# A change to a kernel

A Trainium2 kernel in Tile. Each change is traced through the code before it is run; then its result is given, and at the end why.

## The inputs

From the reference program:

~~~python
D_MODEL = 1024
BATCH = 1
SEQ = 512
DEPTH = 2
N_EVEN = (DEPTH + 1) // 2
N_ODD = DEPTH // 2
ATTN_HEADS = 4
QK_DIM = 64
V_DIM = 2 * QK_DIM
ATTN_WIDTH = ATTN_HEADS * V_DIM
Q_BLOCK = 128
LRU_WIDTH = D_MODEL // 2
LRU_HEADS = 4
LRU_HEAD_DIM = LRU_WIDTH // LRU_HEADS
CONV_WIDTH = 4
LRU_C = 8.0
LRU_MIN_RAD = 0.9
LRU_MAX_RAD = 0.999
Q_COLS = ATTN_HEADS * 2 * QK_DIM
K_COLS = ATTN_HEADS * 2 * QK_DIM
V_COLS = ATTN_WIDTH
IN_COLS = Q_COLS + K_COLS + V_COLS + 2 * LRU_WIDTH
MIX_WIDTH = ATTN_WIDTH + LRU_WIDTH
FOURIER_GROUPS = 4
FOURIER_GROUP_DIM = D_MODEL // FOURIER_GROUPS
D_FF = -(-8 * D_MODEL // (3 * 256)) * 256
EPS = 1e-6
kernel_name = 'hybrid_diffattn_rglru_fnet_encoder'
_drawn_inputs = setup_inputs
def setup_inputs(seed: int = 0) -> dict:
    key = jax.random.key(seed)
    ks = jax.random.split(key, 24)
    f32 = jnp.float32
    D = D_MODEL
    nrm = lambda k, shape, s: jax.random.normal(k, shape, f32) * s
    gain = lambda k, shape: 1.0 + 0.05 * jax.random.normal(k, shape, f32)
    rad2 = jax.random.uniform(ks[20], (N_EVEN, 2, LRU_WIDTH), f32,
                              LRU_MIN_RAD ** 2, LRU_MAX_RAD ** 2)
    a0 = jnp.sqrt(rad2)
    return {
        'x': jax.random.normal(ks[0], (BATCH, SEQ, D), f32),
        'ln_mix_pre': gain(ks[1], (DEPTH, D)),
        'ln_mix_post': gain(ks[2], (DEPTH, D)),
        'ln_ffn_pre': gain(ks[3], (DEPTH, D)),
        'ln_ffn_post': gain(ks[4], (DEPTH, D)),
        'w_in': nrm(ks[5], (N_EVEN, D, IN_COLS), D ** -0.5),
        'w_mix_out': nrm(ks[6], (N_EVEN, MIX_WIDTH, D), MIX_WIDTH ** -0.5),
        'lambda_q1': nrm(ks[7], (N_EVEN, QK_DIM), 0.1),
        'lambda_k1': nrm(ks[8], (N_EVEN, QK_DIM), 0.1),
        'lambda_q2': nrm(ks[9], (N_EVEN, QK_DIM), 0.1),
        'lambda_k2': nrm(ks[10], (N_EVEN, QK_DIM), 0.1),
        'attn_subln': gain(ks[11], (N_EVEN, V_DIM)),
        'conv_w': nrm(ks[12], (N_EVEN, CONV_WIDTH, LRU_WIDTH), CONV_WIDTH ** -0.5),
        'conv_b': nrm(ks[13], (N_EVEN, LRU_WIDTH), 0.01),
        'lru_w_a': nrm(ks[14], (N_EVEN, 2, LRU_HEADS, LRU_HEAD_DIM, LRU_HEAD_DIM), LRU_HEAD_DIM ** -0.5),
        'lru_b_a': nrm(ks[15], (N_EVEN, 2, LRU_WIDTH), 0.01),
        'lru_w_i': nrm(ks[16], (N_EVEN, 2, LRU_HEADS, LRU_HEAD_DIM, LRU_HEAD_DIM), LRU_HEAD_DIM ** -0.5),
        'lru_b_i': nrm(ks[17], (N_EVEN, 2, LRU_WIDTH), 0.01),
        'lru_lambda': jnp.log(a0) - jnp.log1p(-a0),
        'w_fourier_out': nrm(ks[18], (N_ODD, D, D), D ** -0.5),
        'w_ffn_gate': nrm(ks[19], (DEPTH, D, D_FF), D ** -0.5),
        'w_ffn_up': nrm(ks[21], (DEPTH, D, D_FF), D ** -0.5),
        'w_ffn_down': nrm(ks[22], (DEPTH, D_FF, D), D_FF ** -0.5),
    }
def setup_inputs(seed=0):
    import zlib
    import numpy as np
    out = dict(_drawn_inputs(seed))
    spreads = {}
    factors = {'lambda_q2': 5.371,
     'lambda_k2': 26.618,
     'lru_b_a': 51.938,
     'lru_b_i': 31.575,
     'lambda_q1': 64.0,
     'lambda_k1': 64.0}
    for name, (base, spread) in spreads.items():
        noise = np.random.default_rng([zlib.crc32(name.encode()), seed]).standard_normal(out[name].shape)
        drawn = base * np.exp(spread * noise) if base else spread * noise
        out[name] = __import__('jax').numpy.asarray(drawn.astype(out[name].dtype))
    for name, factor in factors.items():
        out[name] = (out[name] * factor).astype(out[name].dtype)
    return out
~~~

## The kernel

This version passes the check below. Lines that stand in the diff are not repeated here, as marked.

~~~python
import math
from contextlib import ExitStack
import numpy as np
import concourse.bass as bass
import concourse.tile as tile
from concourse import mybir
from concourse._compat import with_exitstack
from concourse.masks import make_identity
F32 = mybir.dt.float32
F32R = mybir.dt.float32r
AF = mybir.ActivationFunctionType
ALU = mybir.AluOpType
AX = mybir.AxisListType
P = 128
D = 1024
S = 512
NT = S // P
KD = D // P
DFF = 2816
NF = DFF // P
HEADS = 4
QK = 64
# ... lines 23 to 30 stand in the diff
    ctx: ExitStack,
    tc: tile.TileContext,
    x, ln_mix_pre, ln_mix_post, ln_ffn_pre, ln_ffn_post, w_in, w_mix_out,
    lambda_q1, lambda_k1, lambda_q2, lambda_k2, attn_subln, conv_w, conv_b,
    lru_w_a, lru_b_a, lru_w_i, lru_b_i, lru_lambda, w_fourier_out,
    w_ffn_gate, w_ffn_up, w_ffn_down, alibi, dft_pos, dft_ch,
    out,
):
    nc = tc.nc
    V, A, G, T = nc.vector, nc.scalar, nc.gpsimd, nc.tensor
    const = ctx.enter_context(tc.tile_pool(name="const", bufs=1))
# ... lines 42 to 59 stand in the diff
        return small.tile([P, n], F32, name=nm(name), tag=f"sm{n}")
    def f(ap):
        return ap.bitcast(F32)
    sets = {"name": None, "prev": [], "cur": []}
    def act(out_, in_, func, name, **kw):
        ins = A.activation(out_, in_, func, **kw)
        if sets["name"] != name:
            sets.update(name=name, prev=sets["cur"], cur=[])
        for b in sets["prev"]:
            tc.add_manual_dep(
                ins.ins, b.name,
                mybir.DependencyInfo(mybir.DependencyClass.NoSync, mybir.DependencyReason.DATA),
                reason="table order",
# ... lines 73 to 84 stand in the diff
        T.matmul(ps, lhsT=l[1], rhs=r[0], start=False, stop=stop)
    def gbc(ap, l, name, eng=G):
        g = gpool.tile([P, D], F32, name=nm(name), tag="g")
        eng.dma_start(g, ap[l:l + 1, :].broadcast_to([P, D]))
        return g
    xt = [xpool.tile([P, D], F32, name=f"x{t}", tag=f"x{t}") for t in range(NT)]
    def load_x(t):
# ... lines 92 to 109 stand in the diff
            units.append(unit_cols(w_ffn_gate[l], u * 256))
            units.append(unit_cols(w_ffn_up[l], u * 256))
        for u in range(NF // 2):
            units.append(unit_rows(w_ffn_down[l], u * 256))
    ffn_units(0)
    for u in range(4):
        units.append(unit_rows(w_fourier_out, u * 256))
    ffn_units(1)
    prepped = {}
    emitted = [0]
    consumed = [0]
    def prep_one():
        i = emitted[0]
        if i >= len(units):
            return
        emitted[0] += 1
        kind, ap = units[i]
        halves = []
        for h in range(2):
            raw = raws.tile([P, 1024], F32, name=nm("raw"), tag="raw")
            if kind == "c":
                nc.sync.dma_start(raw.rearrange("p (k c) -> p k c", c=256), ap[:, 4 * h:4 * h + 4, :])
            elif kind == "r":
                nc.sync.dma_start(raw, ap[:, h, :])
# ... lines 134 to 141 stand in the diff
    def next_unit(ahead=3):
        i = consumed[0]
        consumed[0] += 1
        while emitted[0] <= i + ahead and emitted[0] < len(units):
            prep_one()
        return prepped.pop(i)
    def wcol(unit, kt, c0, n):
        hi, lo = unit[kt // 4]
        o = (kt % 4) * 256 + c0
        return hi[:, o:o + n], lo[:, o:o + n]
    ident = const.tile([P, P], F32, name="ident")
    make_identity(nc, ident)
    mhalf = const.tile([P, 4], F32, name="mhalf")
    V.memset(mhalf, -0.5)
    def inv_sqrt(m):
        r = sm("r")
        G.tensor_tensor(out=r, in0=m, in1=mhalf[:, 0:1], op=ALU.pow)
        return r
    def inv_rms(ssa, ssb, n):
        m0, m = sm("m"), sm("m")
        V.tensor_scalar(out=m0, in0=ssa, scalar1=n * EPS, scalar2=None, op0=ALU.add)
        V.tensor_scalar(out=m, in0=ssb, scalar1=m0, scalar2=1.0 / n, op0=ALU.add, op1=ALU.mult)
        return inv_sqrt(m)
    def pre_stats(t, junk):
        ss = [sm("ss"), sm("ss")]
        for h in range(2):
            A.activation(junk[h], xt[t][:, h * S:(h + 1) * S], AF.Square, accum_out=ss[h])
        return inv_rms(ss[0], ss[1], D)
    hn = {}
    def new_hn():
        hn["hi"] = hpool.tile([P, KD, S], F32R, name=nm("hnhi"), tag="hnhi")
        hn["lo"] = hpool.tile([P, KD, S], F32R, name=nm("hnlo"), tag="hnlo")
    def hns(kt, c0=0, n=S):
# ... lines 175 to 181 stand in the diff
            V.scalar_tensor_tensor(out=xs_[h], in0=xt[t][:, sl], scalar=r, in1=g[:, sl], op0=ALU.mult, op1=ALU.mult)
        xn[t] = xs_
    def turn_x(t):
        for h, xh in enumerate(xn.pop(t)):
            pt = bank("pT")
            for k in range(4):
                T.transpose(pt[:, k * P:(k + 1) * P], xh[:, k * P:(k + 1) * P], ident)
            dst = slice(t * P, (t + 1) * P)
# ... lines 190 to 196 stand in the diff
        r = inv_rms(ss[0], ss[1], D)
        for h in range(2):
            sl = slice(h * S, (h + 1) * S)
# ... lines 200 to 206 stand in the diff
        ls = {}
        def w_of(i):
# ... lines 209 to 223 stand in the diff
        for t in range(NT):
            for h in range(2):
                for i in range(nk - tail, nk):
                    mm3(ps[t][h], [a[:, t * P:(t + 1) * P] for a in ls[i]],
                        [b[:, h * S:(h + 1) * S] for b in ws[i]], i == 0, i == nk - 1)
                if late and t >= 2 and h == 0:
                    late(t - 2)
            finish(t, ps[t])
        if late:
            deferred.extend((lambda: late(2), lambda: late(3)))
    deferred = []
    def col_tiles(unit_list, consume, halves):
        if halves:
            pss = [bank("pc") for _ in unit_list]
            for h in range(2):
                for (u, c), ps in zip(unit_list, pss):
                    for kt in range(KD):
                        mm3(ps[:, h * 256:(h + 1) * 256], wcol(u, kt, c, P), hns(kt, h * 256, 256), kt == 0, kt == KD - 1)
                    if deferred and (h == 1 or c == P):
                        deferred.pop(0)()
            for i, ps in enumerate(pss):
                consume(i, ps)
        else:
            for i, (u, c) in enumerate(unit_list):
                ps = bank("pc")
# ... lines 249 to 265 stand in the diff
    V.memset(vrows, 0.0)
    for name, ap in (
        ("cw", conv_w[0].rearrange("k (c p) -> (k c) p", p=P)),
        ("cb", conv_b[0].rearrange("(c p) -> c p", p=P)),
        ("ba", lru_b_a[0].rearrange("d (c p) -> (d c) p", p=P)),
        ("bi", lru_b_i[0].rearrange("d (c p) -> (d c) p", p=P)),
        ("lamv", lru_lambda[0].rearrange("d (c p) -> (d c) p", p=P)),
        ("subg", attn_subln[0].rearrange("(c p) -> c p", p=P)),
        ("g1", ln_mix_pre[1].rearrange("(c p) -> c p", p=P)),
    ):
        n = ap.shape[0]
        nc.sync.dma_start(vrows[row0:row0 + n, :], ap)
        vecs[name] = (row0, n)
        row0 += n
    lv = const.tile([P, 4, QK], F32, name="lv")
    for n, ap in enumerate((lambda_q1, lambda_k1, lambda_q2, lambda_k2)):
        nc.sync.dma_start(lv[:, n, :], ap[0:1, :].broadcast_to([P, QK]))
    uxr = [next_unit(), next_unit()]
    xc, xcs = [None] * 4, [None] * 4
    vcols = const.tile([P, P], F32, name="vcols")
    cw, cb, ba, bi, lamv, subg, g1 = (vcols[:, r:r + n] for r, n in vecs.values())
    def turn_vecs():
# ... lines 288 to 312 stand in the diff
        V.tensor_tensor(out=lj, in0=lv[:, 2 * m, :], in1=lv[:, 2 * m + 1, :], op=ALU.mult)
        V.reduce_sum(out=lam2[:, m:m + 1], in_=lj, axis=AX.X)
    elam = const.tile([P, 2], F32, name="elam")
    act(elam, lam2, AF.Exp, "exp")
    nlam = const.tile([P, 1], F32, name="nlam")
    V.scalar_tensor_tensor(out=nlam, in0=elam[:, 0:1], scalar=LAM_INIT, in1=elam[:, 1:2], op0=ALU.add, op1=ALU.subtract)
    V.tensor_scalar(out=nlam, in0=nlam, scalar1=-1.0, scalar2=None, op0=ALU.mult)
    subg2 = const.tile([P, 1], F32, name="subg2")
    V.tensor_scalar(out=subg2, in0=subg, scalar1=1.0 - LAM_INIT, scalar2=None, op0=ALU.mult)
    n8 = [const.tile([P, 8], F32, name=f"n8_{i}") for i in range(6)]
    V.tensor_scalar(out=n8[0], in0=lamv, scalar1=-1.0, scalar2=None, op0=ALU.mult)
    V.tensor_tensor(out=n8[1], in0=lamv, in1=n8[0], op=ALU.max)
    act(n8[2], n8[1], AF.Exp, "exp", scale=-1.0)
    V.tensor_scalar(out=n8[3], in0=n8[2], scalar1=2.0, scalar2=None, op0=ALU.add)
    V.reciprocal(n8[3], n8[3])
    V.tensor_tensor(out=n8[3], in0=n8[2], in1=n8[3], op=ALU.mult)
    V.tensor_tensor(out=n8[4], in0=n8[3], in1=n8[3], op=ALU.mult)
    V.memset(n8[5], 2.0 / 19.0)
    for k in (17, 15, 13, 11, 9, 7, 5, 3, 1):
        V.tensor_tensor(out=n8[5], in0=n8[5], in1=n8[4], op=ALU.mult)
        V.tensor_scalar(out=n8[5], in0=n8[5], scalar1=2.0 / k, scalar2=None, op0=ALU.add)
    V.tensor_tensor(out=n8[5], in0=n8[5], in1=n8[3], op=ALU.mult)
    V.tensor_scalar(out=n8[0], in0=n8[0], scalar1=0.0, scalar2=None, op0=ALU.max)
    V.tensor_tensor(out=n8[5], in0=n8[5], in1=n8[0], op=ALU.add)
    cl = const.tile([P, 8], F32, name="cl")
# ... lines 338 to 365 stand in the diff
        V.tensor_scalar(out=r, in0=th, scalar1=1.0, scalar2=None, op0=ALU.add)
        V.scalar_tensor_tensor(out=th, in0=th, scalar=2.0, in1=th, op0=ALU.add, op1=ALU.mult)
        lru_ac[d, c] = (r, th, ix)
    hsum = [None] * 4
    def lru_root(d, c):
        a_, q, ix = lru_ac[d, c]
        act(q, q, AF.Sqrt, "sqrt", scale=-1.0)
        G.tensor_tensor(out=ix, in0=ix, in1=q, op=ALU.mult)
    def lru_scan(d, c):
        a_, q, u = lru_ac.pop((d, c))
        if d == 0:
            V.tensor_tensor_scan(out=u, data0=a_, data1=u, initial=0.0, op0=ALU.mult, op1=ALU.add)
            hsum[c] = u
        else:
            V.tensor_tensor_scan(out=u[:, ::-1], data0=a_[:, ::-1], data1=u[:, ::-1], initial=0.0, op0=ALU.mult, op1=ALU.add)
# ... lines 381 to 556 stand in the diff
        V.scalar_tensor_tensor(out=lo, in0=xt[t], scalar=r, in1=f(hi), op0=ALU.mult, op1=ALU.subtract)
        xs[t] = (hi, lo)
    first = [True]
    def after0(t):
        if first[0]:
            first[0] = False
            new_hn()
        pre_norm_tok(t)
# ... lines 565 to 579 stand in the diff
        o = (kt * 2 + z) * 256 + c * P
        return [w[:, o:o + P] for w in chT]
    uts, ups = [None] * 8, {}
    def pos_dft(c, ks):
        if c not in ups:
            ups[c] = bank("put")
# ... lines 586 to 592 stand in the diff
    for c in range(6):
        pos_dft(c, (0, 1, 2))
    for c in range(6):
        pos_dft(c, (3,))
    for c in (6, 7):
        pos_dft(c, (0, 1, 2, 3))
    fT = [None] * 8
    for grp in range(4):
        ut = uts[2 * grp:2 * grp + 2]
        for i in range(2):
            pe, po = bank("pe"), bank("po")
            for kt in range(2):
# ... lines 605 to 626 stand in the diff
_INS = ['x', 'ln_mix_pre', 'ln_mix_post', 'ln_ffn_pre', 'ln_ffn_post', 'w_in', 'w_mix_out',
        'lambda_q1', 'lambda_k1', 'lambda_q2', 'lambda_k2', 'attn_subln', 'conv_w', 'conv_b',
        'lru_w_a', 'lru_b_a', 'lru_w_i', 'lru_b_i', 'lru_lambda', 'w_fourier_out',
        'w_ffn_gate', 'w_ffn_up', 'w_ffn_down']
_SQUEEZE = {'x', 'w_in', 'w_mix_out', 'lru_w_a', 'lru_w_i', 'w_fourier_out'}
def _parts(a):
    def r12(v):
        m, e = np.frexp(v)
        return np.ldexp(np.rint(m * 4096.0) / 4096.0, e)
    hi = r12(a)
    lo = r12(a - hi)
    return np.stack([hi, lo]).astype(np.float32)
def _constants():
    p = np.arange(P)[:, None]
    u = np.arange(896)[None, :]
    slopes = 2.0 ** (-8.0 * np.arange(1, HEADS + 1) / HEADS)
    alibi = (-math.sqrt(QK) * slopes[:, None, None] * np.abs(p - (u - 384))).astype(np.float32)
    s = np.arange(S)
    ang = 2.0 * np.pi * ((s[:, None] * s[None, :]) % S) / S
    pos = np.empty((S, S))
    pos[:, :256] = np.cos(ang[:, :256])
    pos[:, 256] = np.cos(ang[:, 256])
    pos[:, 257:] = np.sin(ang[:, 1:256])
    pos /= math.sqrt(S)
    c = np.arange(256)
    angc = 2.0 * np.pi * ((c[:, None] * c[None, :]) % 256) / 256
    chm = np.stack([np.cos(angc), np.sin(angc)]) / 16.0
    chm = chm.reshape(2, 2, P, 256).transpose(2, 1, 0, 3).reshape(P, 1024)
    return {'alibi': alibi, 'dft_pos': _parts(pos), 'dft_ch': _parts(chm)}
def kernel(**inputs):
    import concourse.bacc as _bacc
    import concourse.tile as _tile
    from concourse.bass_utils import run_bass_kernel_spmd as _run
    nc = _bacc.Bacc("TRN2", target_bir_lowering=False, num_devices=1)
    arrays, args = {}, []
    given = {}
    for name in _INS:
        a = np.ascontiguousarray(inputs[name])
        if name in _SQUEEZE:
            a = a.reshape(a.shape[1:])
        given[name] = a
    given.update(_constants())
    for name, a in given.items():
        arrays[f"in_{name}_dram"] = a
        args.append(nc.dram_tensor(f"in_{name}_dram", a.shape, mybir.dt.from_np(a.dtype), kind="ExternalInput").ap())
    args.append(nc.dram_tensor("out_0_dram", (S, D), F32, kind="ExternalOutput").ap())
    with _tile.TileContext(nc) as tc:
        encoder_kernel(tc, *args)
    r = _run(nc, [arrays], core_ids=[0])
    return r.results[0]["out_0_dram"].reshape(1, S, D)
~~~

## The check

Each version is built for the chip and then run in the instruction-level simulator with its race detector on. The run must end, and the outputs must be finite and agree with the reference within bounds. A version can fail by a data race, a semaphore race, a deadlock, NaN or inf, wrong values, a read of memory that it has not written, or a refusal by the build. The simulator fills memory that was never written with NaN and refuses most reads of bytes that still belong to an earlier tile. Tile gives a tile its slot at its first write; tiles of one tag take their slots in the order in which the code first writes them, while other ready work may be reordered; a deadlock over slots is found when the kernel is built. The race detector takes semaphore waits and drains, with what follows from them, as order. Queue order serves between TensorE's matmuls and transposes, except in the row-tile case below; on another engine it does not order a compute instruction's write after an earlier compute instruction's read, whatever the distance. It also counts as data races, when nothing orders them, two engines on one PSUM bank and 32-partition quadrant, reads included; two matmuls from different row tiles of one tiling mode into one bank and quadrant; and two Pool instructions in which different Q7 cores both read or both write the same 16 partitions, the cores being counted from each operand's start partition. A wait on an engine's compute instruction covers its earlier compute instructions. Most reads of SBUF or PSUM bytes last written under another tensor's name are refused, padding included.

## Change 1, to the kernel above

~~~diff
--- before.py
+++ after.py
@@ -23,8 +23,7 @@
 EPS = 1e-6
 LAM_INIT = 0.2
 LRU_C = 8.0
-NSLOT = 33
-NW4 = 16
+NTILE = 33
 NRAW = 3
 @with_exitstack
 def encoder_kernel(
@@ -42,18 +41,19 @@
     xpool = ctx.enter_context(tc.tile_pool(name="xpool", bufs=1))
     hpool = ctx.enter_context(tc.tile_pool(name="hpool", bufs=1))
     gpool = ctx.enter_context(tc.tile_pool(name="gpool", bufs=2))
-    opool = ctx.enter_context(tc.tile_pool(name="opool", bufs=3))
     raws = ctx.enter_context(tc.tile_pool(name="raws", bufs=NRAW))
-    w4 = ctx.enter_context(tc.tile_pool(name="w4", bufs=NW4))
-    slots = ctx.enter_context(tc.tile_pool(name="slots", bufs=NSLOT))
+    tiles = ctx.enter_context(tc.tile_pool(name="tiles", bufs=NTILE))
     small = ctx.enter_context(tc.tile_pool(name="small", bufs=8))
     psum = ctx.enter_context(tc.tile_pool(name="psum", bufs=8, space=bass.MemoryType.PSUM))
     uid = [0]
     def nm(s):
         uid[0] += 1
         return f"{s}_{uid[0]}"
-    def slot(name, dtype=F32):
-        return slots.tile([P, S], dtype, name=nm(name), tag="s")
+    def tile1k(name, dtype=F32):
+        return tiles.tile([P, 1024], dtype, name=nm(name), tag="t")
+    def pair(name, dtype=F32):
+        t_ = tile1k(name, dtype)
+        return t_[:, 0:S], t_[:, S:2 * S]
     def bank(name):
         return psum.tile([P, S], F32, name=nm(name), tag="ps")
     def sm(name, n=1):
@@ -73,12 +73,9 @@
             )
         sets["cur"].append(ins.ins)
         return ins
-    def split(hi, lo, src, hi_eng="act"):
-        if hi_eng == "act":
-            A.copy(hi, src)
-        else:
-            V.tensor_copy(hi, src)
-        V.tensor_tensor(out=lo, in0=src, in1=f(hi), op=ALU.subtract)
+    def split(hi, lo, src, lo_eng=V):
+        A.copy(hi, src)
+        lo_eng.tensor_tensor(out=lo, in0=src, in1=f(hi), op=ALU.subtract)
     def mm3(ps, l, r, start, stop):
         T.matmul(ps, lhsT=l[0], rhs=r[0], start=start, stop=False)
         T.matmul(ps, lhsT=l[0], rhs=r[1], start=False, stop=False)
@@ -92,18 +89,17 @@
         nc.sync.dma_start(xt[t], x[t * P:(t + 1) * P, :])
     load_x(0)
     g_pre0 = gbc(ln_mix_pre, 0, "gpre", nc.sync)
-    load_x(1)
     units = []
     def unit_cols(ap, c0):
         return ("c", ap[:, c0:c0 + 256].rearrange("(kt p) f -> p kt f", p=P))
     def unit_rows(ap, r0):
         return ("r", ap[r0:r0 + 256, :].rearrange("(kt p) f -> p kt f", p=P))
-    for u in (6, 7, 4, 5, "lru", 0, 2, 1, 3, 8, 9):
+    for u in (4, 5, 6, 7, "lru", 0, 2, 1, 3, 8, 9):
         if u == "lru":
             units.append(("l", None))
         else:
             units.append(unit_cols(w_in, u * 256))
-    for u in (0, 2, 1, 3):
+    for u in (0, 2, 3, 1):
         units.append(unit_rows(w_mix_out, u * 256))
     def ffn_units(l):
         for u in range(NF // 2):
@@ -134,8 +130,7 @@
             else:
                 nc.sync.dma_start(raw.rearrange("p (dh j) -> p dh j", j=P),
                                   (lru_w_a, lru_w_i)[h].rearrange("d h i j -> i (d h) j"))
-            hi = w4.tile([P, 1024], F32R, name=nm("whi"), tag="w4")
-            lo = w4.tile([P, 1024], F32R, name=nm("wlo"), tag="w4")
+            hi, lo = tile1k("whi", F32R), tile1k("wlo", F32R)
             split(hi, lo, raw)
             halves.append((hi, lo))
         prepped[i] = halves
@@ -175,7 +170,7 @@
         return hn["hi"][:, kt, c0:c0 + n], hn["lo"][:, kt, c0:c0 + n]
     xn = {}
     def pre_norm(t, g):
-        xs_ = [slot("xn"), slot("xn")]
+        xs_ = pair("xn")
         r = pre_stats(t, xs_)
         for h in range(2):
             sl = slice(h * S, (h + 1) * S)
@@ -190,7 +185,7 @@
             pv = pt.rearrange("p (k c) -> p k c", c=P)
             split(hn["hi"][:, h * 4:h * 4 + 4, dst], hn["lo"][:, h * 4:h * 4 + 4, dst], pv)
     def post_norm(t, ps, g):
-        ys = [slot("y"), slot("y")]
+        ys = pair("y")
         ss = [sm("ss"), sm("ss")]
         for h in range(2):
             A.activation(ys[h], ps[h], AF.Square, accum_out=ss[h])
@@ -200,7 +195,7 @@
             y = ys[h]
             V.scalar_tensor_tensor(out=y, in0=ps[h], scalar=r, in1=g[:, sl], op0=ALU.mult, op1=ALU.mult)
             (G, V)[h].tensor_tensor(out=xt[t][:, sl], in0=xt[t][:, sl], in1=y, op=ALU.add)
-    def proj_tok(ks, lhs, tail, finish, late=None, hook=None):
+    def proj_tok(ks, lhs, chunk, tail, finish, late=None, hook=None):
         ps = [[bank("pj"), bank("pj")] for _ in range(NT)]
         nk = len(ks)
         ws = {}
@@ -209,15 +204,17 @@
             if i not in ws:
                 ws[i], ws[i + 1] = next_unit(3 if i + 2 < nk else 2)
             return ws[i]
-        for i in range(nk - tail):
-            w = w_of(i)
-            l = lhs(ks[i])
+        for i0 in range(0, nk - tail, chunk):
             for t in range(NT):
-                for h in range(2):
-                    mm3(ps[t][h], [a[:, t * P:(t + 1) * P] for a in l],
-                        [b[:, h * S:(h + 1) * S] for b in w], i == 0, False)
+                for i in range(i0, i0 + chunk):
+                    w = w_of(i)
+                    if i not in ls:
+                        ls[i] = lhs(ks[i])
+                    for h in range(2):
+                        mm3(ps[t][h], [a[:, t * P:(t + 1) * P] for a in ls[i]],
+                            [b[:, h * S:(h + 1) * S] for b in w], i == 0, False)
             if hook:
-                hook(i)
+                hook(i0)
         for i in range(nk - tail, nk):
             w_of(i)
             ls[i] = lhs(ks[i])
@@ -249,17 +246,34 @@
                 for kt in range(KD):
                     mm3(ps, wcol(u, kt, c, P), hns(kt), kt == 0, kt == KD - 1)
                 consume(i, ps)
+    vs = []
+    def make_v(t):
+        ps = bank("pv")
+        for j in range(2):
+            for kt in range(KD):
+                mm3(ps[:, j * 256:(j + 1) * 256], hns(kt, t * P, P), wcol(uv[j], kt, 0, 256), kt == 0, kt == KD - 1)
+        hl = pair("v", F32R)
+        split(*hl, ps)
+        vs.append(hl)
     new_hn()
-    for t in range(2):
+    pre_norm(0, g_pre0)
+    turn_x(0)
+    prep_one()
+    load_x(1)
+    pre_norm(1, g_pre0)
+    prep_one()
+    load_x(2)
+    load_x(3)
+    uv = [next_unit(0), next_unit(0)]
+    make_v(0)
+    turn_x(1)
+    for t in range(2, NT):
         pre_norm(t, g_pre0)
-        turn_x(t)
+    make_v(1)
     prep_one()
     for t in range(2, NT):
-        load_x(t)
-    prep_one()
-    for t in range(2, NT):
-        pre_norm(t, g_pre0)
-        deferred.append(lambda t=t: turn_x(t))
+        turn_x(t)
+        make_v(t)
     vecs = {}
     row0 = 0
     vrows = const.tile([P, P], F32, name="vrows")
@@ -288,25 +302,21 @@
         pvec = bank("pvec")
         T.transpose(pvec[:, 0:P], vrows, ident)
         V.tensor_copy(vcols, pvec[:, 0:P])
-    deferred.append(turn_vecs)
-    vs = []
-    def make_v(t):
-        ps = bank("pv")
-        for j in range(2):
-            for kt in range(KD):
-                mm3(ps[:, j * 256:(j + 1) * 256], hns(kt, t * P, P), wcol(uv[j], kt, 0, 256), kt == 0, kt == KD - 1)
-        hi, lo = slot("vhi", F32R), slot("vlo", F32R)
-        split(hi, lo, ps)
-        vs.append((hi, lo))
     def take_xr(c, ps):
-        y = slot("xc")
+        y = tile1k("xc")[:, 0:S]
         A.activation(y, ps, AF.Identity, bias=cb[:, c:c + 1], scale=cw[:, 8 + c:9 + c])
         for k, (o, i_) in ((0, (slice(2, S), slice(0, S - 2))), (1, (slice(1, S), slice(0, S - 1))), (3, (slice(0, S - 1), slice(1, S)))):
             V.scalar_tensor_tensor(out=y[:, o], in0=ps[:, i_], scalar=cw[:, k * 4 + c:k * 4 + c + 1], in1=y[:, o], op0=ALU.mult, op1=ALU.add)
-        hi, lo = slot("xchi", F32R), slot("xclo", F32R)
-        split(hi, lo, y)
-        xc[c], xcs[c] = y, (hi, lo)
-    col_tiles([(uxr[0], 0), (uxr[0], P), (uxr[1], 0), (uxr[1], P)], take_xr, True)
+        xc[c], xcs[c] = y, pair("xcs", F32R)
+        split(*xcs[c], y)
+    def make_xr(c):
+        ps = bank("pxr")
+        for kt in range(KD):
+            mm3(ps, wcol(uxr[c // 2], kt, (c % 2) * P, P), hns(kt), kt == 0, kt == KD - 1)
+        take_xr(c, ps)
+    turn_vecs()
+    make_xr(0)
+    make_xr(1)
     lam2 = const.tile([P, 2], F32, name="lam2")
     lj = const.tile([P, QK], F32, name="lj")
     for m in range(2):
@@ -338,28 +348,26 @@
     clh = const.tile([P, 8], F32, name="clh")
     V.tensor_scalar(out=cl, in0=n8[5], scalar1=-LRU_C, scalar2=None, op0=ALU.mult)
     V.tensor_scalar(out=clh, in0=cl, scalar1=0.5, scalar2=None, op0=ALU.mult)
-    uv = [next_unit(), next_unit()]
-    make_v(0)
-    make_v(1)
     ulru = next_unit()
     gates = {}
-    for c in range(4):
+    def make_gates(c):
         for d in range(2):
-            g2 = []
-            for a_, b_ in ((0, ba), (1, bi)):
+            g2 = pair("gate")
+            for n, b_ in enumerate((ba, bi)):
                 ps = bank("pg")
                 o = (d * 4 + c) * P
-                mm3(ps, [w[:, o:o + P] for w in ulru[a_]], xcs[c], True, True)
-                y = slot("gate")
-                act(y, ps, AF.Sigmoid, "sigmoid", bias=b_[:, d * 4 + c:d * 4 + c + 1])
-                g2.append(y)
+                mm3(ps, [w[:, o:o + P] for w in ulru[n]], xcs[c], True, True)
+                act(g2[n], ps, AF.Sigmoid, "sigmoid", bias=b_[:, d * 4 + c:d * 4 + c + 1])
             G.tensor_tensor(out=g2[1], in0=g2[1], in1=xc[c], op=ALU.mult)
             gates[d, c] = g2
     lru_ac = {}
+    thp = {}
     def lru_decay(d, c):
         r, ix = gates[d, c]
+        if d == 0:
+            thp[c] = pair("th")
         j = d * 4 + c
-        th = slot("th")
+        th = thp[c][d]
         act(th, r, AF.Tanh, "exp", scale=clh[:, j:j + 1])
         act(r, r, AF.Exp, "exp", scale=cl[:, j:j + 1])
         V.scalar_tensor_tensor(out=th, in0=r, scalar=1.0, in1=th, op0=ALU.add, op1=ALU.mult)
@@ -381,176 +389,183 @@
             G.tensor_tensor(out=hsum[c], in0=hsum[c], in1=u, op=ALU.add)
     qks = {}
     bias = {}
-    attn_units = {}
-    def proj_qk(h):
-        b = w4.tile([P, 1024], F32, name=nm("bias"), tag="w4")
-        G.dma_start(b[:, 0:896], alibi[h])
-        bias[h] = b
-        if h % 2 == 0:
-            attn_units[h] = attn_units[h + 1] = (next_unit(), next_unit())
-        qk = []
-        for u in attn_units[h]:
-            ps = bank("pqk")
-            for kt in range(KD):
-                mm3(ps, wcol(u, kt, (h % 2) * P, P), hns(kt), kt == 0, kt == KD - 1)
-                if kt == KD // 2 - 1:
-                    yield
-            hi, lo = slot("qkhi", F32R), slot("qklo", F32R)
-            split(hi, lo, ps)
-            qk.append((hi, lo))
-            qks[h] = qk
-            yield
+    def proj_qk(h0):
+        qh = {}
+        for z in range(2):
+            u = next_unit(2)
+            for h in (h0, h0 + 1):
+                if z == 0:
+                    bias[h] = tile1k("bias")
+                    G.dma_start(bias[h][:, 0:896], alibi[h])
+                ps = bank("pqk")
+                for kt in range(KD):
+                    mm3(ps, wcol(u, kt, (h - h0) * P, P), hns(kt), kt == 0, kt == KD - 1)
+                    if kt == KD // 2 - 1:
+                        yield
+                qh[z, h] = pair("qk", F32R)
+                split(*qh[z, h], ps)
+                if z == 1:
+                    qks[h] = (qh[0, h], qh[1, h])
+                yield
     probs = {}
+    sums = {}
     def scores(h, t):
         q_, k_ = qks[h]
-        pr, sums = [], sm("sums", 2)
+        pr = pair("p")
+        if t == 0:
+            sums[h] = sm("sums", 8)
+        s_ = sums[h]
         for m in range(2):
             sl = slice(m * QK, (m + 1) * QK)
             ps = bank("psc")
             mm3(ps, [a[sl, t * P:(t + 1) * P] for a in q_], [a[sl, :] for a in k_], True, True)
-            p_ = slot("p")
             mx = sm("mx")
-            V.tensor_tensor_reduce(out=p_, in0=ps, in1=bias[h][:, 384 - t * P:384 - t * P + S],
+            V.tensor_tensor_reduce(out=pr[m], in0=ps, in1=bias[h][:, 384 - t * P:384 - t * P + S],
                                    op0=ALU.add, op1=ALU.max, scale=1.0 / math.sqrt(QK), scalar=-3.0e38, accum_out=mx)
             V.tensor_scalar(out=mx, in0=mx, scalar1=-1.0, scalar2=None, op0=ALU.mult)
-            act(p_, p_, AF.Exp, "exp", bias=mx, accum_out=sums[:, m:m + 1])
-            pr.append(p_)
-        V.reciprocal(sums, sums)
+            act(pr[m], pr[m], AF.Exp, "exp", bias=mx, accum_out=s_[:, m * NT + t:m * NT + t + 1])
         c1 = sm("c1")
-        V.tensor_tensor(out=c1, in0=sums[:, 1:2], in1=nlam, op=ALU.mult)
-        A.activation(pr[1], pr[1], AF.Copy, scale=c1)
-        V.scalar_tensor_tensor(out=pr[0], in0=pr[0], scalar=sums[:, 0:1], in1=pr[1], op0=ALU.mult, op1=ALU.add)
+        V.reciprocal(c1, s_[:, NT + t:NT + t + 1])
+        V.scalar_tensor_tensor(out=c1, in0=c1, scalar=nlam, in1=s_[:, t:t + 1], op0=ALU.mult, op1=ALU.mult)
+        V.scalar_tensor_tensor(out=pr[0], in0=pr[1], scalar=c1, in1=pr[0], op0=ALU.mult, op1=ALU.add)
         probs[h, t] = pr[0]
-    aTs = {}
+    aT = {}
     def turn(h, t):
         a_ = probs.pop((h, t))
+        if t % 2 == 0:
+            aT[h] = [tile1k("aT", F32R).rearrange("p (k q) -> p k q", q=2 * P) for _ in range(2)]
         pT = bank("paT")
         for kt in range(4):
             T.transpose(pT[:, kt * P:(kt + 1) * P], a_[:, kt * P:(kt + 1) * P], ident)
-        hi, lo = slot("aThi", F32R), slot("aTlo", F32R)
-        split(hi, lo, pT)
-        aTs[h, t] = (hi, lo)
+        split(*[a[:, :, (t % 2) * P:(t % 2 + 1) * P] for a in aT[h]], pT.rearrange("p (k q) -> p k q", q=P))
+    poT, oT, pos_, on = {}, {}, {}, {}
+    def av(h, j):
+        if j == 0:
+            poT[h] = bank("poT")
+        for kt in range(4):
+            mm3(poT[h][:, j * 256:(j + 1) * 256], [b[:, h * P:(h + 1) * P] for b in vs[kt]], [a[:, kt, :] for a in aT[h]], kt == 0, kt == 3)
+        if j == 1:
+            oT[h] = pair("oT")
+            A.copy(oT[h][0], poT[h])
+    def norm_o(h):
+        po = bank("po")
+        for t in range(NT):
+            T.transpose(po[:, t * P:(t + 1) * P], oT[h][0][:, t * P:(t + 1) * P], ident)
+        o = oT[h][1]
+        A.activation(o, po, AF.Square)
+        m = sm("m4", 4)
+        V.reduce_sum(out=m, in_=o.rearrange("p (t d) -> p t d", d=P), axis=AX.X)
+        s2 = sm("s2", 4)
+        V.scalar_tensor_tensor(out=s2, in0=sums[h][:, 0:NT], scalar=P * EPS, in1=sums[h][:, 0:NT], op0=ALU.mult, op1=ALU.mult)
+        V.tensor_tensor(out=m, in0=m, in1=s2, op=ALU.add)
+        V.tensor_scalar(out=m, in0=m, scalar1=1.0 / P, scalar2=None, op0=ALU.mult)
+        r = sm("r4", 4)
+        G.tensor_tensor(out=r, in0=m, in1=mhalf, op=ALU.pow)
+        for t in range(NT):
+            A.activation(o[:, t * P:(t + 1) * P], po[:, t * P:(t + 1) * P], AF.Copy, scale=r[:, t:t + 1])
+        on[h] = o
     mixT = [None] * 8
-    oT = {}
-    def av(h, t):
-        a_ = aTs.pop((h, t))
-        ps = bank("pav")[:, 0:P]
-        for kt in range(4):
-            mm3(ps, [b[:, kt * P:(kt + 1) * P] for b in a_], [b[:, h * P:(h + 1) * P] for b in vs[kt]], kt == 0, kt == 3)
-        o = opool.tile([P, 2 * P], F32, name=nm("o"), tag="o")
-        ss, m = sm("ss"), sm("m")
-        A.activation(o[:, P:2 * P], ps, AF.Square, accum_out=ss)
-        V.tensor_scalar(out=m, in0=ss, scalar1=1.0 / P, scalar2=EPS, op0=ALU.mult, op1=ALU.add)
-        A.activation(o[:, 0:P], ps, AF.Copy, scale=inv_sqrt(m))
-        oT[h, t] = o
-    poT = {}
-    def turn_o(h, t):
-        if t == 0:
-            poT[h] = bank("poT")
-        pT = poT[h]
-        T.transpose(pT[:, t * P:(t + 1) * P], oT.pop((h, t))[:, 0:P], ident)
-        if t == NT - 1:
-            hi, lo = slot("mxhi", F32R), slot("mxlo", F32R)
-            A.activation(hi, pT, AF.Copy, scale=subg2)
-            V.scalar_tensor_tensor(out=lo, in0=pT, scalar=subg2, in1=f(hi), op0=ALU.mult, op1=ALU.subtract)
-            mixT[h] = (hi, lo)
-    def take_yg(c, ps):
-        y = slot("gelu")
-        act(y, ps, AF.Gelu_apprx_tanh, "gelu")
-        V.tensor_tensor(out=y, in0=y, in1=hsum[c], op=ALU.mult)
-        hi, lo = slot("mxhi", F32R), slot("mxlo", F32R)
-        split(hi, lo, y)
-        mixT[4 + c] = (hi, lo)
-    def proj_yg(cs):
-        for c in cs:
+    def turn_o(h):
+        pT = bank("pmT")
+        for t in range(NT):
+            T.transpose(pT[:, t * P:(t + 1) * P], on[h][:, t * P:(t + 1) * P], ident)
+        hi, lo = mixT[h] = pair("mx", F32R)
+        A.activation(hi, pT, AF.Copy, scale=subg2)
+        V.scalar_tensor_tensor(out=lo, in0=pT, scalar=subg2, in1=f(hi), op0=ALU.mult, op1=ALU.subtract)
+    yg = [None] * 4
+    ygp = [None] * 2
+    def proj_yg():
+        for c in range(4):
             if c % 2 == 0:
-                attn_units["yg"] = next_unit()
+                u = next_unit(2)
+                ygp[c // 2] = pair("yg")
             ps = bank("pyg")
             for kt in range(KD):
-                mm3(ps, wcol(attn_units["yg"], kt, (c % 2) * P, P), hns(kt), kt == 0, kt == KD - 1)
+                mm3(ps, wcol(u, kt, (c % 2) * P, P), hns(kt), kt == 0, kt == KD - 1)
                 if kt == KD // 2 - 1:
                     yield
+            if c < 3:
+                A.copy(ygp[c // 2][c % 2], ps)
+                ps = ygp[c // 2][c % 2]
             yg[c] = ps
             yield
-    yg = {}
+    def take_yg(c):
+        y = ygp[c // 2][c % 2]
+        act(y, yg[c], AF.Gelu_apprx_tanh, "gelu")
+        V.tensor_tensor(out=y, in0=y, in1=hsum[c], op=ALU.mult)
+        mixT[4 + c] = pair("mx", F32R)
+        split(*mixT[4 + c], y)
+    fill = proj_qk(0)
+    make_xr(2)
+    make_gates(0)
+    make_xr(3)
+    make_gates(1)
+    next(fill)
+    make_gates(2)
+    next(fill)
+    make_gates(3)
     lru = [(d, c) for c in range(4) for d in range(2)]
     for dc in lru:
         lru_decay(*dc)
-    make_v(2)
-    make_v(3)
-    for _ in proj_qk(0):
+    for _ in fill:
         pass
     for dc in lru:
         lru_root(*dc)
     steps = [(h, t) for h in range(HEADS) for t in range(NT)]
-    for i in range(len(steps) + 4):
-        if i < len(steps):
-            h, t = steps[i]
-            if t == 0:
-                fill = proj_qk(h + 1) if h + 1 < HEADS else proj_yg((0, 1))
-            scores(h, t)
-            next(fill)
-            if h + 1 == HEADS and t == NT - 1:
-                fill = proj_yg((2, 3))
-        else:
+    n = len(steps)
+    for i in range(n + 5):
+        if i < n:
+            scores(*steps[i])
+            if i % 8 == 0:
+                fill = proj_qk(2) if i == 0 else proj_yg()
             next(fill)
         if 2 * i < len(lru):
             lru_scan(*lru[2 * i])
             lru_scan(*lru[2 * i + 1])
-        if 0 <= i - 1 < len(steps):
+        if 0 <= i - 2 < n and steps[i - 2][1] % 2:
+            av(steps[i - 2][0], steps[i - 2][1] // 2)
+        if 0 <= i - 1 < n:
             turn(*steps[i - 1])
-        if 0 <= i - 2 < len(steps):
-            av(*steps[i - 2])
-        if 0 <= i - 4:
-            turn_o(*steps[i - 4])
-        if i == len(steps):
-            take_yg(0, yg[0])
-            take_yg(1, yg[1])
-    take_yg(2, yg[2])
-    take_yg(3, yg[3])
-    def take_yg(c, ps):
-        y = slot("gelu")
-        act(y, ps, AF.Gelu_apprx_tanh, "gelu")
-        V.tensor_tensor(out=y, in0=y, in1=hsum[c], op=ALU.mult)
-        hi, lo = slot("mxhi", F32R), slot("mxlo", F32R)
-        split(hi, lo, y)
-        mixT[4 + c] = (hi, lo)
+        if 0 <= i - 3 < n and steps[i - 3][1] == NT - 1:
+            norm_o(steps[i - 3][0])
+        if 0 <= i - 5 < n and steps[i - 5][1] == NT - 1:
+            turn_o(steps[i - 5][0])
+        if i == n:
+            for c in range(4):
+                take_yg(c)
     def ffn(l, after, hook=None):
         gated = [None] * NF
-        sig = {}
         def consume(i, ps, u):
             fc = 2 * u + (i % 2)
             if i < 2:
-                y = slot("sig")
-                act(y, ps, AF.Silu, "silu")
-                sig[fc] = y
+                if i == 0:
+                    gated[fc], gated[fc + 1] = pair("gated")
+                act(gated[fc], ps, AF.Silu, "silu")
             else:
-                y = sig.pop(fc)
-                V.tensor_tensor(out=y, in0=y, in1=ps, op=ALU.mult)
-                gated[fc] = y
+                V.tensor_tensor(out=gated[fc], in0=gated[fc], in1=ps, op=ALU.mult)
         for u in range(NF // 2):
             ug = next_unit(3 if u else 1)
             uu = next_unit(3 if u else 0)
             col_tiles([(ug, 0), (ug, P), (uu, 0), (uu, P)], lambda i, ps, u=u: consume(i, ps, u), u == 0)
         g = gbc(ln_ffn_post, l, "gpost")
         def lhs(k):
-            hi, lo = slot("ghi", F32R), slot("glo", F32R)
-            split(hi, lo, gated[k])
-            return hi, lo
+            hl = pair("gs", F32R)
+            split(*hl, gated[k])
+            return hl
         def finish(t, ps):
             post_norm(t, ps, g)
             after(t)
-        proj_tok(range(NF), lhs, 4, finish, hook=hook)
+        proj_tok(range(NF), lhs, 2, 4, finish, hook=hook)
     g_post0 = gbc(ln_mix_post, 0, "gpost")
     g_fpre0 = gbc(ln_ffn_pre, 0, "gpre")
     new_hn()
     def fin0(t, ps):
         post_norm(t, ps, g_post0)
         pre_norm(t, g_fpre0)
-    proj_tok((0, 1, 4, 5, 2, 3, 6, 7), lambda k: mixT[k], 4, fin0, turn_x)
+    proj_tok((0, 1, 4, 5, 6, 7, 2, 3), lambda k: mixT[k], 4, 4, fin0, turn_x)
     xs = [None] * NT
     def pre_norm_tok(t):
-        r = pre_stats(t, [slot("junk"), slot("junk")])
+        r = pre_stats(t, pair("junk"))
         hi = hn["hi"][:, 2 * t:2 * t + 2, :].rearrange("p a b -> p (a b)")
         lo = hn["lo"][:, 2 * t:2 * t + 2, :].rearrange("p a b -> p (a b)")
         A.activation(hi, xt[t], AF.Copy, scale=r)
@@ -565,15 +580,15 @@
     posT = []
     def load_dft(i):
         if 8 <= i < 12:
-            k = i - 8
-            hi, lo = slot("poshi", F32R), slot("poslo", F32R)
-            G.dma_start(hi, dft_pos[0, k * P:(k + 1) * P, :])
-            G.dma_start(lo, dft_pos[1, k * P:(k + 1) * P, :])
-            posT.append((hi, lo))
+            for k in (i - 8, i - 7):
+                hi, lo = pair("pos", F32R)
+                G.dma_start(hi, dft_pos[0, k * P:(k + 1) * P, :])
+                G.dma_start(lo, dft_pos[1, k * P:(k + 1) * P, :])
+                posT.append((hi, lo))
     ffn(0, after0, load_dft)
     chT = []
     for n in range(2):
-        w = w4.tile([P, 1024], F32R, name=nm("ch"), tag="w4")
+        w = tile1k("ch", F32R)
         G.dma_start(w, dft_ch[n])
         chT.append(w)
     def ch(kt, z, c):
@@ -586,7 +601,7 @@
         for k in ks:
             mm3(ups[c], [a[:, c * P:(c + 1) * P] for a in xs[k]], posT[k], k == 0, k == 3)
         if ks[-1] == 3:
-            hi, lo = slot("uhi", F32R), slot("ulo", F32R)
+            hi, lo = pair("u", F32R)
             A.activation(hi, ups[c], AF.Copy, scale=g1[:, c:c + 1])
             V.scalar_tensor_tensor(out=lo, in0=ups[c], scalar=g1[:, c:c + 1], in1=f(hi), op0=ALU.mult, op1=ALU.subtract)
             uts[c] = (hi, lo)
@@ -605,22 +620,20 @@
                 mm3(pe[:, 0:258], ch(kt, 0, i), [a[:, 0:258] for a in ut[kt]], kt == 0, kt == 1)
             for kt in range(2):
                 mm3(po[:, 0:256], ch(kt, 1, i), [a[:, 256:512] for a in ut[kt]], kt == 0, kt == 1)
-            e = slot("e")
+            e, y = pair("e")
             A.copy(e[:, 0:258], pe[:, 0:258])
-            y = slot("fy")
             V.tensor_copy(y[:, 0:257:256], e[:, 0:257:256])
             V.tensor_tensor(out=y[:, 1:256], in0=e[:, 1:256], in1=po[:, 1:256], op=ALU.subtract)
             V.tensor_tensor(out=y[:, 511:256:-1], in0=e[:, 1:256], in1=po[:, 1:256], op=ALU.add)
-            hi, lo = slot("fhi", F32R), slot("flo", F32R)
-            split(hi, lo, y)
-            fT[2 * grp + i] = (hi, lo)
+            fT[2 * grp + i] = pair("f", F32R)
+            split(*fT[2 * grp + i], y)
     g_post1 = gbc(ln_mix_post, 1, "gpost")
     g_fpre1 = gbc(ln_ffn_pre, 1, "gpre")
     new_hn()
     def fin1(t, ps):
         post_norm(t, ps, g_post1)
         pre_norm(t, g_fpre1)
-    proj_tok(range(8), lambda k: fT[k], 4, fin1, turn_x)
+    proj_tok(range(8), lambda k: fT[k], 4, 4, fin1, turn_x)
     def after1(t):
         nc.sync.dma_start(out[t * P:(t + 1) * P, :], xt[t])
     ffn(1, after1)
~~~

### Trace

Step 1. The diff in order.
- Constants and pools: `opool`, `w4` (16 x 4 KiB) and `slots` (33 x 2 KiB) become `tiles`, 33 x 4 KiB, tag "t"; `pair` gives its two halves.
- `split` drops `hi_eng`.
- Units are reordered: w_in 4,5,6,7,lru,0,2,1,3,8,9 and mix 0,2,3,1.
- `prep_one`, `pre_norm` and `post_norm` use tag "t".
- `proj_tok` gains `chunk`, with t outside i.
- The prologue makes V first; xr goes per column tile.
- `make_gates`, `lru_decay`: gate and `th` pairs.
- `proj_qk(h0)` serves two heads.
- `scores`: sums in `sm8`, normalisation postponed.
- `turn`/`av`/`norm_o`/`turn_o`: aT with 256 queries, output transposed.
- `proj_yg`, `take_yg`, step loop.
- `ffn`, `load_dft`, Fourier: pairs.

Step 2. Space. Removed: 3x1024 + 16x4096 + 33x2048 = 136192 B. Added: 33x4096 = 135168 B. Tag sm2 goes while sm8 and sm4 come, at most a few hundred bytes at eight buffers each. Net growth is not positive.

Step 3. Do units match consumers? `uv` takes units 0,1 = w_in 4,5 (columns 1024..1535, V). `uxr` takes 6,7. `ulru` is index 4. `proj_qk(0)` takes 0 (Q) and 2 (K), `proj_qk(2)` 1 and 3, `proj_yg` 8 and 9. Mix rows 0,2,3,1 meet ks (0,1,4,5,6,7,2,3). All agree.

Step 4. Prologue reads. `make_v(0)` follows `turn_x(0)`; `make_v(1)` follows `turn_x(1)`; 2 and 3 follow theirs in the loop. `load_x(2)`, `load_x(3)` precede `pre_norm`. `next_unit(0)` twice finds emitted = 2, so both pops exist. `turn_vecs()` stands before `make_xr(0)`, which reads `cb` and `cw`. Every read has its writer.

Step 5. Slots of tag "t", first part. After V: 4 v tiles. `uxr` emits units up to 6: units 2..6 take 20, so 24 beside the 8 of `uv`, whose last reads are already issued. xr 0,1 add 4 and free unit 2; `ulru` emits unit 7: 28. `make_xr(2)` 30, `make_gates(0)` 32, back to 30; `make_xr(3)` 32, then unit 3 goes: 28. gates(1) ends at 28, bias0 29, gates(2) peaks at 31, qk 30, gates(3) 32, and after xc3, xcs3 and ulru are released 26. Four `th` tiles: 30.

Step 6. Rest of `fill`: bias1 31; the last matmul on unit 5 precedes the K-side `next_unit(2)`, which emits unit 8: qk(0,1) included, 28 + 4 = 32. qk(1,0) makes 33, exactly full. The matmuls on unit 6 all precede the write of qk(1,1): 29 + 1 = 30. `lru_root` is the last reader of q, so the th tiles go: 26.

Step 7. Loop, first trips. i=0: p 27, unit 9 31, bias2 32, and the scan of c=0 frees gate(1,0): 31. i=1: p 32, qk(0,2) 33, aT needs two more. Releases: gate(1,1) by scan, and p(0,0), whose transposes come before the split that writes aT. Total 33. i=2: p(0,2) would be the 34th tile. Can anything free a slot? `lru_scan` for c=2 allocates no "t" tile and its inputs are ready; turn(0,1) writes into the existing aT, takes only a PSUM bank behind two psc and one pqk, and frees p(0,1). Those are ready work that may be reordered past the waiting write. bias3 takes the other release. This is a wait, not a cycle.

Step 8. i=3: gate(1,3) and unit 7 go before qk(0,3); with bias0 and head 0's qk gone, 26 at the end. i=4: p and unit 10 give 31. i=5: p, qk 32; `av(0,1)` stands before `turn(1,0)`, frees aT before `oT` is written: 32. i=6: 33, back to 32. i=7: p 33, unit 8 freed, ends 26. i=8: p, unit 11: 31. i=9: ygp0, oT: 32. i=10, 11: peak 33, then unit 9 goes. i=12: 30 with unit 12. i=13: 31; i=14: 32; i=15 ends near 24. The tail at i=16 adds 4 mixT tiles. No deadlock appears.

Step 9. Generators: `proj_qk` yields 2x2x2 = 8, used at i=0..7; `proj_yg` yields 8, used at i=8..15. The prologue's two `next` plus the draining loop suit the first. No StopIteration. The range n+5 reaches i=20, where `turn_o(3)` runs; `norm_o(3)` is at 18.

Step 10. FFN slots. At u=10 five units are live (20), ten gated pairs, one new: 31. In `proj_tok`, chunk 2 holds 4 units, 2 gs pairs and the falling gated tiles, under 30 with pos. `hook(i0)` sees 8 and 10 and loads k = 0,1 and 2,3: four pos entries, none twice. The tail has 16 + 4 + 4 plus y and junk. Mix: 8 mixT + 20 for units = 28.

Step 11. Arithmetic. c1 = nlam·s0/s1, so pr[0] = s0·(p0/s0 + nlam·p1/s1). The output is s0 times the old one. `norm_o` forms (sum o² + P·EPS·s0²)/P, and o·m^-0.5 equals the old normalised value. Column t of sums belongs to queries t·128+p, matching po after the transpose. The scaling agrees.

Step 12. Shapes. aT is [128, 4, 256]; `turn` writes 128 columns at (t%2)·128; `av` gives lhsT = v [keys, d], rhs [keys, 256], output [d, 256]. All bytes of aT are written before av(h, j). At i=3 `av` stands before `turn`, so `aT[h]` is not yet rebound.

Step 13. PSUM. poT has two groups with start in one bank. The Trainium skill's PSUM page says a first matmul clears the bits of the whole bank but not data; group j=0 is finished by then and j=1 uses other columns, so no partial sum is lost. poT stays open for two trips, yg[3] for two: at most two long-held banks of 8. GpSimd gets only SBUF operands (`r`, `m`, `mhalf`, gates and others), as that page requires.

Step 14. Unwritten bytes: bias is read within columns 0..895, all written by DMA; xc uses only its first half; ygp[1][1] is first written by the gelu; sums columns are written by accumulation before use. `s_` has 8 columns, index at most 7. `split` has no remaining caller with `hi_eng`, and `slot`, `w4`, `opool` have no remaining users.

Step 15. Table order: gelu waits on the exp activations, all issued by i=15; decay's exp follows the sigmoids of gates(3). No backward edge arises.

Step 16. Forecast: a pass. The riskiest place is the first write of p(0,2) with 33 tiles live; `lru_scan(*lru[2 * i + 1])` and `turn(*steps[i - 1])`, which take no new "t" slot there, close it. What remains is a miscount of slots, which would be a deadlock.

Verdict before the run: it passes the check (chance of passing: 82 in 100).

### Result

The version passed the check.

## Why change 1 passed

A near version read memory that it had not written, or went out of bounds:

~~~text
RuntimeError: Attempt to read data for sbuf tensor aT_190_1181 (id: 168) accessed memory that's potentially conflicting with
  - p_164_1048 (line 53, id: 151)
~~~

From that version to this one:

~~~diff
--- before.py
+++ after.py
@@ -523,8 +523,8 @@
             lru_scan(*lru[2 * i])
             lru_scan(*lru[2 * i + 1])
+        if 0 <= i - 2 < n and steps[i - 2][1] % 2:
+            av(steps[i - 2][0], steps[i - 2][1] // 2)
         if 0 <= i - 1 < n:
             turn(*steps[i - 1])
-        if 0 <= i - 2 < n and steps[i - 2][1] % 2:
-            av(steps[i - 2][0], steps[i - 2][1] // 2)
         if 0 <= i - 3 < n and steps[i - 3][1] == NT - 1:
             norm_o(steps[i - 3][0])
~~~

The easiest place to break is the rebinding of `aT[h]`. In `turn`, `if t % 2 == 0:` puts two new tiles under the same key `h`, and each `turn` fills 128 of their 256 query columns. `av(h, j)` looks `aT[h]` up when it is issued and reads all 256.

At i=3 the loop issues `av(0, 0)` and `turn(0, 2)`. In this version the `av` lines come first, so its matmuls name the tiles that `turn(0, 0)` and `turn(0, 1)` filled.

In the near version `turn(0, 2)` ran first, so `av(0, 0)` named the fresh pair, of which only columns 0..127 were written. The other half still held an earlier tile's bytes. The message fits: a read of `aT_190_1181` meets `p_164_1048`, a probability tile of the same tag "t". That the failing read is `av(0, 0)` at i=3 is likely; the message names no instruction.

After t=3 the next `turn` belongs to another head, so only the first pair of each head was exposed. The earlier kernel keyed `aTs[h, t]`, where either order names the right tile.

The deciding rule is in the code: Python binds the tile at issue, and Tile then orders accesses to the tile named. The refusal of stale bytes is the check's rule and the message's.

The trace in hindsight. The forecast was right. Step 12 decided it: "At i=3 `av` stands before `turn`, so `aT[h]` is not yet rebound". Recounted: 136192 B removed against 135168 B added; 33 tiles live when p(0,2) asks for a slot, 26 after i=3; eight yields per generator; last trip i=20. The near message shows that the order in Step 12 was the fragile point; Step 16 put the slot count first instead. The pass settles the doubt about a slot deadlock left in Step 16 for the build. It says nothing about a chip run, which is not run.

To carry over. When a change keys a tile in a Python dict by head alone and rebinds it every second trip, run the trips around each rebinding and check that the consumer of the full tile is issued before the call that replaces it.
